# A change to a kernel

A Trainium2 kernel in Tile. Each change is traced through the code before it is run; then its result is given, and at the end why.

## The inputs

From the reference program:

~~~python
D_MODEL = 2048
BATCH = 1
SEQ = 256
DEPTH = 1
D_MIX = D_MODEL
RET_HEADS = 8
RET_DK = 128
RET_DV = 128
RET_QK_WIDTH = RET_HEADS * RET_DK
RET_WIDTH = RET_HEADS * RET_DV
RET_CHUNK = 128
SWA_HEADS = 16
SWA_KV_HEADS = 2
SWA_HEAD_DIM = 64
SWA_WIDTH = SWA_HEADS * SWA_HEAD_DIM
SWA_KV_WIDTH = SWA_KV_HEADS * SWA_HEAD_DIM
WINDOW = 128
MEM_LEN = 256
XA_HEADS = 4
XA_HEAD_DIM = D_MODEL // XA_HEADS
D_FF = 5632
ROPE_THETA = 10000.0
EPS = 1e-6
IN_SIZES = [RET_QK_WIDTH, RET_QK_WIDTH, RET_WIDTH, RET_WIDTH, SWA_WIDTH, SWA_KV_WIDTH, SWA_KV_WIDTH]
IN_COLS = sum(IN_SIZES)
IN_SPLITS = [int(v) for v in np.cumsum(IN_SIZES)[:-1]]
kernel_name = "hymba_retention_swa_macaron_block"
_drawn_inputs = setup_inputs
def setup_inputs(seed: int = 0) -> dict:
    key = jax.random.key(seed)
    ks = jax.random.split(key, 24)
    f32 = jnp.float32
    L, D = DEPTH, D_MODEL
    def w(k, shape, fan_in):
        return jax.random.normal(k, shape, f32) * (fan_in ** -0.5)
    def gain(k, shape):
        return 1.0 + 0.02 * jax.random.normal(k, shape, f32)
    return {
        "x": jax.random.normal(ks[0], (BATCH, SEQ, D), f32),
        "mem": jax.random.normal(ks[1], (BATCH, MEM_LEN, D), f32),
        "ffn1_norm": gain(ks[2], (L, D)),
        "ffn1_w_gate": w(ks[3], (L, D, D_FF), D),
        "ffn1_w_up": w(ks[4], (L, D, D_FF), D),
        "ffn1_w_down": w(ks[5], (L, D_FF, D), D_FF),
        "mix_norm": gain(ks[6], (L, D)),
        "w_in": w(ks[7], (L, D, IN_COLS), D),
        "ret_gn_gain": gain(ks[8], (L, RET_WIDTH)),
        "swa_sinks": 0.5 * jax.random.normal(ks[9], (L, SWA_HEADS), f32),
        "w_out": w(ks[10], (L, D_MIX, D), D_MIX),
        "xa_norm": gain(ks[11], (L, D)),
        "mem_norm": gain(ks[12], (L, D)),
        "xa_wq": w(ks[13], (L, D, D), D),
        "xa_wkv": w(ks[14], (L, D, 2 * D), D),
        "xa_wo": w(ks[15], (L, D, D), D),
        "ffn2_norm": gain(ks[16], (L, D)),
        "ffn2_w_gate": w(ks[17], (L, D, D_FF), D),
        "ffn2_w_up": w(ks[18], (L, D, D_FF), D),
        "ffn2_w_down": w(ks[19], (L, D_FF, D), D_FF),
        "final_norm": gain(ks[20], (D,)),
    }
def setup_inputs(seed=0):
    import zlib
    import numpy as np
    out = dict(_drawn_inputs(seed))
    spreads = {}
    factors = {'ffn1_norm': 5.414,
     'mix_norm': 3.41,
     'ret_gn_gain': 7.801,
     'swa_sinks': 62.656,
     'xa_norm': 8.0,
     'mem_norm': 8.0,
     'ffn2_norm': 7.964,
     'final_norm': 8.242}
    for name, (base, spread) in spreads.items():
        noise = np.random.default_rng([zlib.crc32(name.encode()), seed]).standard_normal(out[name].shape)
        drawn = base * np.exp(spread * noise) if base else spread * noise
        out[name] = __import__('jax').numpy.asarray(drawn.astype(out[name].dtype))
    for name, factor in factors.items():
        out[name] = (out[name] * factor).astype(out[name].dtype)
    return out
~~~

## The kernel

This version passes the check below.

~~~python
import math
from contextlib import ExitStack
import numpy as np
import concourse.bass as bass
import concourse.tile as tile
from concourse import mybir
from concourse.masks import make_identity
from concourse._compat import with_exitstack
F32 = mybir.dt.float32
F32R = mybir.dt.float32r
AF = mybir.ActivationFunctionType
ALU = mybir.AluOpType
AX = mybir.AxisListType
P = 128
S = 256
D = 2048
DFF = 5632
KD = D // P
RH = 8
SH = 16
EPS = 1e-6
NEG = -3.0e38
C_COSR, C_SINR, C_COSS, C_SINS, C_MASK, C_END = 0, 256, 512, 640, 768, 1024
G_FFN1, G_MIX, G_XA, G_MEM, G_FFN2, G_GN = 0, 16, 32, 48, 64, 80
LOOKAHEAD = 3
TAIL = 4
WARM = 12
FIRST = 8
SWA_EVERY = 5
@with_exitstack
def decoder_block(ctx: ExitStack, tc: tile.TileContext, a: dict, out: bass.AP):
    nc = tc.nc
    const = ctx.enter_context(tc.tile_pool(name="const", bufs=1))
    wpool = ctx.enter_context(tc.tile_pool(name="wpool", bufs=4))
    work = ctx.enter_context(tc.tile_pool(name="work", bufs=1))
    small = ctx.enter_context(tc.tile_pool(name="small", bufs=8))
    ps_acc = ctx.enter_context(tc.tile_pool(name="ps_acc", bufs=2, space=bass.MemoryType.PSUM))
    ps_tmp = ctx.enter_context(tc.tile_pool(name="ps_tmp", bufs=4, space=bass.MemoryType.PSUM))
    uid = [0]
    def nm(s):
        uid[0] += 1
        return f"{s}_{uid[0]}"
    def blk(dt=F32R):
        return work.tile([P, 4, 2, S], dt, tag="blk", name=nm("blk"), bufs=13)
    def t2k(dt=F32):
        return work.tile([P, 512], dt, tag="t2k", name=nm("t2k"), bufs=10)
    def tmp_ps(dt=F32):
        return ps_tmp.tile([P, 512], dt, tag="tmp", name=nm("tmp"))
    def sm(n, tag="sm"):
        return small.tile([P, n], F32, tag=tag, name=nm(tag))
    def copy(dst, src, **kw):
        return nc.scalar.activation(dst, src, AF.Copy, **kw)
    def halves(hi, lo, src):
        copy(hi, src)
        nc.vector.tensor_tensor(lo, src, hi, ALU.subtract)
    hT = [const.tile([P, 4, S], F32, tag=f"h{b}", name=f"h{b}") for b in range(4)]
    gains = const.tile([P, 88], F32, tag="gains", name="gains")
    ident = const.tile([P, P], F32, tag="ident", name="ident")
    identr = const.tile([P, P], F32R, tag="identr", name="identr")
    ctab = const.tile([P, C_END], F32, tag="ctab", name="ctab")
    sinks = const.tile([P, SH], F32, tag="sinks", name="sinks")
    mhalf = const.tile([P, 4], F32, tag="mhalf", name="mhalf")
    nc.scalar.dma_start(gains, a["gains"])
    make_identity(nc, ident)
    nc.vector.memset(mhalf, -0.5)
    nc.vector.tensor_copy(identr, ident)
    ones = const.tile([P, P], F32, tag="ones", name="ones")
    nc.vector.memset(ones, 1.0)
    warm = tmp_ps()
    for _ in range(WARM):
        nc.tensor.matmul(warm[:, :P], ident, ident, start=True, stop=True)
    st = {}
    units = []
    tasks = []
    clock = [0]
    def later(delay, fn):
        tasks.append((clock[0] + delay, len(tasks), fn))
    def when(ready, delay, fn):
        def attempt():
            if ready():
                fn()
            else:
                later(1, attempt)
        later(delay, attempt)
    def run_due():
        while True:
            due = [x for x in tasks if x[0] <= clock[0]]
            if not due:
                return
            x = min(due, key=lambda x: (x[0], x[1]))
            tasks.remove(x)
            x[2]()
    def run_until(ready):
        while not ready():
            x = min(tasks, key=lambda x: (x[0], x[1]))
            tasks.remove(x)
            x[2]()
    class Unit:
        def __init__(self, w, index, n, lhs, done, blocks, turned=False, per_half=False):
            self.w, self.n, self.lhs, self.done = w[index], n, lhs, done
            self.blocks, self.turned, self.per_half = list(blocks), turned, per_half
            units.append(self)
        def steps(self):
            per = 1024 // self.n
            out = [
                (self, b, range(i * per, (i + 1) * per), b * (4 // per) + i)
                for b in self.blocks
                for i in range(4 // per)
            ]
            return [x + (i == 0, i == len(out) - 1) for i, x in enumerate(out)]
    def load(w, piece, count):
        wf = wpool.tile([P, 2, 1024], F32, tag="wf", name=nm("wf"), bufs=3)
        nc.sync.dma_start(wf[:, :count, :], w[piece : piece + count].rearrange("c p n -> p c n"))
        return [wf[:, i, :] for i in range(count)]
    def split(wf, n, parts):
        wh, wl = (wpool.tile([P, 1024], F32R, tag=x, name=nm(x)) for x in ("wh", "wl"))
        for i in range(parts):
            cs = slice(i * 1024 // parts, (i + 1) * 1024 // parts)
            halves(wh[:, cs], wl[:, cs], wf[:, cs])
        return [x.rearrange("p (k n) -> p k n", n=n) for x in (wh, wl)]
    def pin():
        prev = {}
        for ins in nc.cur_bb.bb.instructions:
            if ins.engine in prev:
                tc.add_manual_dep(
                    ins, prev[ins.engine].name,
                    mybir.DependencyInfo(mybir.DependencyClass.NoSync, mybir.DependencyReason.DATA),
                    reason="program order",
                )
            prev[ins.engine] = ins
    def run_stream():
        steps = [x for u in units for x in u.steps()]
        steps[:FIRST] = [x for y in zip(steps[: FIRST // 2], steps[FIRST // 2 : FIRST]) for x in y]
        loaded = []
        for i in range(0, FIRST, 2):
            wf = wpool.tile([P, 2, 1024], F32, tag="wf", name=nm("wf"), bufs=3)
            cuts = (0, 512, 1024) if i == 0 else (0, 1024)
            for lo, hi in zip(cuts, cuts[1:]):
                load_x(i // 2, lo // S, hi // S)
                nc.sync.dma_start(wf[:, 0, lo:hi], steps[i][0].w[steps[i][3], :, lo:hi])
            nc.sync.dma_start(wf[:, 1, :], steps[i + 1][0].w[steps[i + 1][3]])
            loaded.extend(wf[:, j, :] for j in range(2))
        ready = {}
        nxt = [0]
        def prepare(upto):
            while nxt[0] < min(upto, len(steps)):
                at = nxt[0]
                if at == len(loaded):
                    u, piece = steps[at][0], steps[at][3]
                    two = at + 1 < len(steps) and steps[at + 1][0] is u and steps[at + 1][3] == piece + 1
                    loaded.extend(load(u.w, piece, 1 + two))
                ready[at] = split(loaded[at], steps[at][0].n, 2 if at == 0 else 1)
                nxt[0] += 1
        def by_tokens(u, acc, x, wh, wl, ks, t, first, last):
            ts = slice(t * P, (t + 1) * P)
            o = acc[:, t, : u.n]
            for i, k in enumerate(ks):
                three(
                    o, x[:, k, 0, ts], x[:, k, 1, ts], wh[:, i, :], wl[:, i, :],
                    first and i == 0, last and i == len(ks) - 1,
                )
        wide_first = [True]
        def by_weights(acc, x, wh, wl, first, last):
            wide = first or (wide_first[0] and not last)
            wide_first[0] = not wide
            def main_pass(closing):
                for k in range(4):
                    for f in range(2):
                        nc.tensor.matmul(
                            acc[:, f, :], wh[:, k, f * P : (f + 1) * P], x[:, k, :, :],
                            start=first and k == 0, stop=closing and k == 3,
                        )
            def low_pass():
                for k in range(4):
                    for f in range(2):
                        nc.tensor.matmul(
                            acc[:, f, :S], wl[:, k, f * P : (f + 1) * P], x[:, k, 0, :], start=False, stop=False
                        )
            if wide:
                main_pass(False)
                low_pass()
            else:
                low_pass()
                main_pass(last)
        held = []
        for at, (u, b, ks, _, first, last) in enumerate(steps):
            if at < FIRST:
                prepare(at + 1)
                run_due()
                prepare(at + 2)
            else:
                run_due()
                if at == FIRST:
                    pin()
                prepare(at + 1 + LOOKAHEAD)
            run_until(lambda: b in u.lhs)
            x = u.lhs[b]
            if first:
                u.acc = [ps_acc.tile([P, 2, 512], F32, tag="acc", name=nm("acc"))] * 2
                if u.per_half:
                    u.acc[1] = ps_acc.tile([P, 2, 512], F32, tag="acc", name=nm("acc"))
            wh, wl = ready.pop(at)
            if u.turned:
                by_weights(u.acc[0], x, wh, wl, first, last)
            else:
                for t in range(2):
                    y = (u, u.acc[t], x, wh, wl, ks, t, first, last)
                    if u.per_half and t == 1 and at >= len(steps) - TAIL:
                        held.append(y)
                    else:
                        by_tokens(*y)
            clock[0] += 1
            if last:
                if u.per_half:
                    u.done(u.acc[0], 0)
                    for y in held:
                        by_tokens(*y)
                    u.done(u.acc[1], 1)
                else:
                    u.done(u.acc[0])
        run_until(lambda: not tasks)
    def turn(src):
        tp = [tmp_ps() for _ in range(2)]
        for kk in range(4):
            for t in range(2):
                nc.tensor.transpose(
                    tp[kk // 2][:, (kk % 2) * S + t * P : (kk % 2) * S + (t + 1) * P], src(t, kk), ident
                )
        return tp
    def split_turned(tp, gcol):
        x = blk()
        for b in range(2):
            v = tp[b].rearrange("p (k s) -> p k s", k=2)
            if gcol is None:
                ks = slice(2 * b, 2 * b + 2)
                halves(x[:, ks, 0, :], x[:, ks, 1, :], v)
            else:
                gained(x[:, 2 * b : 2 * b + 2], v, gcol + 2 * b)
        return x
    def gained(x, v, gcol):
        for k in range(v.shape[1]):
            g = gains[:, gcol + k : gcol + k + 1]
            copy(x[:, k, 0, :], v[:, k, :], scale=g)
            nc.vector.scalar_tensor_tensor(x[:, k, 1, :], v[:, k, :], g, x[:, k, 0, :], ALU.mult, ALU.subtract)
    class Norm:
        def __init__(self, gcol, name):
            self.gcol = gcol
            self.blocks = {}
            self.rs = const.tile([P, 2], F32, tag=name, name=name)
            self.sums = self.rows = None
            self.left = 4
        def block(self, b, src):
            x = blk()
            k = 0
            for v in src:
                gained(x[:, k : k + v.shape[1]], v, self.gcol + 4 * b + k)
                k += v.shape[1]
            self.blocks[b] = x
        def stat(self, src):
            for v in src:
                for k in range(0, v.shape[1], 2):
                    y = t2k()
                    nc.scalar.activation(y.rearrange("p (k s) -> p k s", k=2), v[:, k : k + 2, :], AF.Square)
                    if self.sums is None:
                        self.sums = y
                    else:
                        nc.vector.tensor_tensor(self.sums, self.sums, y, ALU.add)
            self.left -= 1
            if self.left == 0:
                later(3, self.finish)
        def finish(self):
            tp = tmp_ps()
            for t in range(2):
                for i in range(2):
                    at = i * S + t * P
                    nc.tensor.matmul(
                        tp[:, t : t + 1], self.sums[:, at : at + P], ones[:, :1], start=i == 0, stop=i == 1
                    )
            ms = sm(2, "ms")
            nc.vector.tensor_scalar(ms, tp[:, :2], 1.0 / D, EPS, ALU.mult, ALU.add)
            nc.gpsimd.tensor_tensor(self.rs, ms, mhalf[:, :2], ALU.pow)
            later(3, self.spread)
        def spread(self):
            tp = tmp_ps()
            for t in range(2):
                rep = t2k()[:, :P]
                nc.vector.tensor_scalar(rep, ones, self.rs[:, t : t + 1], None, ALU.mult)
                nc.tensor.transpose(tp[:, t * P : (t + 1) * P], rep, ident)
            self.rows = work.tile([P, S], F32, tag="rows", name=nm("rows"), bufs=2)
            copy(self.rows, tp[:, :S])
        def scale(self, t):
            return self.rs[:, t : t + 1]
        def scale_turned(self, x):
            run_until(lambda: self.rows is not None)
            r = self.rows.rearrange("p (o s) -> p o s", o=1).broadcast_to([P, 2, S])
            nc.vector.tensor_tensor(x, x, r, ALU.mult)
    def total(acc):
        x = t2k().rearrange("p (f s) -> p f s", f=2)
        copy(x, acc[:, :, S:])
        nc.vector.tensor_tensor(x, acc[:, :, :S], x, ALU.add)
        return x
    def three(o, ah, al, bh, bl, start, stop):
        nc.tensor.matmul(o, ah, bh, start=start, stop=False)
        nc.tensor.matmul(o, ah, bl, start=False, stop=False)
        nc.tensor.matmul(o, al, bh, start=False, stop=stop)
    def add_to_h(j, acc, factor):
        v = hT[j // 2][:, 2 * (j % 2) : 2 * (j % 2) + 2, :]
        x = t2k().rearrange("p (f s) -> p f s", f=2)
        copy(x, acc[:, :, S:], scale=factor)
        nc.vector.tensor_tensor(v, v, x, ALU.add)
        nc.vector.scalar_tensor_tensor(v, acc[:, :, :S], factor, v, ALU.mult, ALU.add)
    def to_h(w, lhs, factor, blocks, norm=None, then=None):
        def done(acc, j):
            add_to_h(j, acc, factor)
            if norm is not None and j % 2 == 1:
                norm.block(j // 2, [hT[j // 2]])
                norm.stat([hT[j // 2]])
            if then is not None:
                then(j)
        for j in range(8):
            Unit(w, j, 256, lhs, lambda acc, j=j: done(acc, j), blocks, turned=True)
    def ffn(norm, w_gate, w_up, down):
        gated = {}
        made = {}
        acts = {}
        def gate_done(b, f):
            def done(acc):
                s = total(acc)
                def finish():
                    norm.scale_turned(s)
                    nc.scalar.activation(s, s, AF.Silu)
                    gated[b, f] = s
                when(lambda: norm.rows is not None, 1, finish)
            return done
        def up_done(b, f):
            def done(acc):
                s = total(acc)
                def finish():
                    norm.scale_turned(s)
                    nc.vector.tensor_tensor(s, s, gated.pop((b, f)), ALU.mult)
                    if f == 0:
                        made[b] = blk()
                    fs = slice(2 * f, 2 * f + 2)
                    halves(made[b][:, fs, 0, :], made[b][:, fs, 1, :], s)
                    if f == 1:
                        acts[b] = made[b]
                when(lambda: (b, f) in gated, 1, finish)
            return done
        for g, fbs in enumerate((range(0, 6), range(6, 11))):
            for b in fbs:
                for f in range(2):
                    Unit(w_gate, 2 * b + f, 256, norm.blocks, gate_done(b, f), range(4), turned=True)
                    Unit(w_up, 2 * b + f, 256, norm.blocks, up_done(b, f), range(4), turned=True)
            down(g, acts, fbs)
    n1 = Norm(G_FFN1, "n1")
    for b in range(4):
        later(2 * b, lambda b=b: n1.block(b, [hT[b]]))
        later(FIRST + b, lambda b=b: n1.stat([hT[b]]))
    def load_x(b, lo, hi):
        nc.sync.dma_start(hT[b][:, lo:hi, :], a["x"][b * P : (b + 1) * P, lo:hi, :])
    def load_tables():
        nc.sync.dma_start(ctab, a["ctab"])
        nc.sync.dma_start(sinks, a["sinks"])
    later(24, load_tables)
    nmix = Norm(G_MIX, "nmix")
    def near_mix(j):
        if j == 2:
            st["dmat"] = blk(F32).rearrange("p k c s -> p (k c) s")
            nc.sync.dma_start(st["dmat"], a["dmat"].rearrange("p (n s) -> p n s", n=RH))
    def ffn1_down(g, acts, fbs):
        if g == 0:
            to_h(a["ffn1_w_down"], acts, 0.5, fbs)
        else:
            to_h(a["ffn1_w_down"], acts, 0.5, fbs, nmix, near_mix)
    ffn(n1, a["ffn1_w_gate"], a["ffn1_w_up"], ffn1_down)
    mixT = {}
    def rope(x, t, nh, dst):
        c, s1, s2 = (
            ctab[:, at + t * 64 : at + t * 64 + w].rearrange("p (o d) -> p o d", o=1).broadcast_to([P, nh, w])
            for at, w in ((C_COSS, 64), (C_SINS, 32), (C_SINS + 32, 32))
        )
        r = t2k()[:, : nh * 64].rearrange("p (n d) -> p n d", n=nh)
        nc.vector.tensor_tensor(r[:, :, :32], x[:, :, 32:], s1, ALU.mult)
        nc.vector.tensor_tensor(r[:, :, 32:], x[:, :, :32], s2, ALU.mult)
        nc.vector.tensor_tensor(x, x, c, ALU.mult)
        nc.vector.tensor_tensor(dst, x, r, ALU.add)
    def scaled(acc, t, n, norm):
        x = t2k()
        copy(x[:, :n], acc[:, t, :n], scale=norm.scale(t))
        return x
    def skv_done(acc):
        box = blk().rearrange("p k c s -> p (k c s)")
        st["k"] = box[:, :1024].rearrange("p (g c s) -> p g c s", g=2, c=2)
        st["v"] = box[:, 1024:1536].rearrange("p (t c d) -> p t c d", t=2, c=2)
        kd = []
        for t in range(2):
            x = scaled(acc, t, 256, nmix)
            halves(st["v"][:, t, 0, :], st["v"][:, t, 1, :], x[:, P:S])
            r = t2k()[:, :S].rearrange("p (g c d) -> p g c d", g=2, c=2)
            rope(x[:, :P].rearrange("p (g d) -> p g d", g=2), t, 2, r[:, :, 0, :])
            nc.vector.tensor_copy(r[:, :, 1, :], r[:, :, 0, :])
            kd.append(r)
        def turned():
            tp = tmp_ps()
            for g in range(2):
                for t in range(2):
                    nc.tensor.transpose(
                        tp[:, g * S + t * P : g * S + (t + 1) * P], kd[t][:, g, :, :].rearrange("p c d -> p (c d)"),
                        ident,
                    )
            halves(st["k"][:, :, 0, :], st["k"][:, :, 1, :], tp.rearrange("p (g s) -> p g s", g=2))
        later(4, turned)
    def swa_group(g, t, heads, q, probs):
        nh = len(heads)
        nkey = (t + 1) * P
        per = S // nkey
        s = t2k()
        sv3 = s.rearrange("p (n k) -> p n k", n=nh)
        mask = ctab[:, C_MASK + S - nkey : C_MASK + S].rearrange("p (o k) -> p o k", o=1).broadcast_to([P, per, nkey])
        for b in range(2):
            ps = tmp_ps().rearrange("p (n c k) -> p n c k", n=per, c=2)
            for n in range(per):
                nc.tensor.matmul(
                    ps[:, n, :, :], q[:, heads[b * per + n], t * P : (t + 1) * P], st["k"][:, g, :, :nkey],
                    start=True, stop=True,
                )
            sb = sv3[:, b * per : (b + 1) * per, :]
            nc.vector.scalar_tensor_tensor(sb, ps[:, :, 0, :], 64 ** -0.5, mask, ALU.mult, ALU.add)
            nc.vector.scalar_tensor_tensor(sb, ps[:, :, 1, :], 64 ** -0.5, sb, ALU.mult, ALU.add)
        h0 = g * 8 + heads[0]
        sk = sinks[:, h0 : h0 + nh]
        m, nmx, den, es = (sm(4, x)[:, :nh] for x in ("m", "nmx", "den", "es"))
        nc.vector.tensor_reduce(m, sv3, AX.X, ALU.max)
        nc.vector.tensor_tensor(m, m, sk, ALU.max)
        nc.vector.tensor_scalar(nmx, m, -1.0, None, ALU.mult)
        nc.vector.tensor_tensor(es, sk, m, ALU.subtract)
        for n in range(nh):
            nc.scalar.activation(sv3[:, n, :], sv3[:, n, :], AF.Exp, bias=nmx[:, n : n + 1], accum_out=den[:, n : n + 1])
        nc.scalar.activation(es, es, AF.Exp)
        nc.vector.tensor_tensor(den, den, es, ALU.add)
        nc.vector.reciprocal(den, den)
        nc.vector.tensor_tensor(
            sv3, sv3, den.rearrange("p (n o) -> p n o", o=1).broadcast_to([P, nh, nkey]), ALU.mult
        )
        def second():
            tp = tmp_ps()
            for n in range(4):
                nc.tensor.transpose(tp[:, n * P : (n + 1) * P], s[:, n * P : (n + 1) * P], ident)
            tv = tp.rearrange("p (n b s) -> p n b s", n=nh, b=t + 1)
            if not probs:
                if t == 0:
                    probs.append([t2k(F32R).rearrange("p (n s) -> p n s", n=4) for _ in range(2)])
                else:
                    x = blk().rearrange("p k c s -> p k (c s)").rearrange("p k (n s) -> p k n s", n=4)
                    probs.extend([x[:, 2 * kb, :, :], x[:, 2 * kb + 1, :, :]] for kb in range(2))
            ns = slice(heads[0] % 4, heads[0] % 4 + nh)
            for kb in range(t + 1):
                hi, lo = probs[kb]
                halves(hi[:, ns, :], lo[:, ns, :], tv[:, :, kb, :])
            if ns.stop == 4:
                later(3, lambda: swa_values(g, t, heads[-1] // 4, probs))
        later(5, second)
    def swa_values(g, t, u, probs):
        o = tmp_ps()
        for odd in range(2):
            od = o[:64, odd * S : (odd + 1) * S]
            for kb in range(t + 1):
                ph, pl = (x[:, odd::2, :] for x in probs[kb])
                vh, vl = (st["v"][:, kb, c, g * 64 : (g + 1) * 64] for c in range(2))
                three(od, vh, vl, ph, pl, kb == 0, kb == t)
        x = st["swa"][g][:, 2 * u : 2 * u + 2, :, t * P : (t + 1) * P]
        for odd in range(2):
            rows = slice(odd * 64, odd * 64 + 64)
            halves(x[rows, :, 0, :], x[rows, :, 1, :], o[:64, odd * S : (odd + 1) * S].rearrange("p (k s) -> p k s", k=2))
        st["swa_left"] -= 1
        if st["swa_left"] == 0:
            mixT[2], mixT[3] = st["swa"]
    def sq_done(g):
        def done(acc):
            if g == 0:
                st["swa"] = [blk() for _ in range(2)]
                st["swa_left"] = 8
            z = blk().rearrange("p k c s -> p (k c s)").rearrange("p (t n c d) -> p t n c d", t=2, n=8, c=2)
            q = blk().rearrange("p k c s -> p (k c) s")
            for t in range(2):
                x = scaled(acc, t, 512, nmix)
                r = t2k().rearrange("p (n d) -> p n d", n=8)
                rope(x.rearrange("p (n d) -> p n d", n=8), t, 8, r)
                halves(z[:, t, :, 0, :], z[:, t, :, 1, :], r)
            def turned(b):
                for n in (4 * b, 4 * b + 2):
                    tp = tmp_ps(F32R)
                    for i in range(2):
                        for t in range(2):
                            nc.tensor.transpose(
                                tp[:, i * S + t * P : i * S + (t + 1) * P],
                                z[:, t, n + i, :, :].rearrange("p c d -> p (c d)"), identr,
                            )
                    copy(q[:, n : n + 2, :], tp.rearrange("p (n s) -> p n s", n=2))
                probs = []
                for t, heads, p in (
                    (0, range(4 * b, 4 * b + 4), []),
                    (1, range(4 * b, 4 * b + 2), probs),
                    (1, range(4 * b + 2, 4 * b + 4), probs),
                ):
                    st["swa_at"] = max(st.get("swa_at", 0) + SWA_EVERY, clock[0] + 1)
                    later(st["swa_at"] - clock[0], lambda t=t, heads=tuple(heads), p=p: swa_group(g, t, heads, q, p))
            later(5, lambda: turned(0))
            later(6, lambda: turned(1))
        return done
    def rqk_done(g, which, f):
        def done(acc):
            x = total(acc)
            def finish():
                if "rot" not in st:
                    st["rot"] = ctab[:, C_COSR : C_COSR + 512].rearrange("p (c s) -> p c s", c=2)
                    nmix.scale_turned(st["rot"])
                if which == 0 and f == 0:
                    st["qk"] = blk(F32)
                qk = st["qk"]
                cos, sin = (
                    st["rot"][:, c, :].rearrange("p (o s) -> p o s", o=1).broadcast_to([P, 2, S]) for c in range(2)
                )
                r = t2k().rearrange("p (f s) -> p f s", f=2)
                nc.vector.tensor_tensor(r[:64], x[64:], sin[64:], ALU.mult)
                nc.vector.tensor_tensor(r[64:], x[:64], sin[:64], ALU.mult)
                nc.vector.tensor_tensor(x, x, cos, ALU.mult)
                nc.vector.tensor_tensor(qk[:, 2 * f : 2 * f + 2, which, :], x, r, ALU.add)
                if which == 1:
                    for i in (2 * f, 2 * f + 1):
                        later(2 + i % 2, lambda i=i: ret_scores(g, i, qk))
            later(1, finish)
        return done
    def ret_scores(g, i, qk):
        ps = tmp_ps()
        nc.tensor.matmul(ps[:, :S], qk[:, i, 1, :P], qk[:, i, 0, :], start=True, stop=True)
        nc.tensor.matmul(ps[:, S : S + P], qk[:, i, 1, P:], qk[:, i, 0, P:], start=True, stop=True)
        sT = t2k()
        dm = st["dmat"][:, g * 4 + i, :]
        nc.vector.tensor_tensor(sT[:, :S], ps[:, :S], dm, ALU.mult)
        nc.vector.tensor_tensor(sT[:, S : S + P], ps[:, S : S + P], dm[:, :P], ALU.mult)
        st["sT", g, i] = sT
    def rv_done(g):
        def done(acc):
            v = [scaled(acc, t, 512, nmix) for t in range(2)]
            st["ret"] = v
            def half(t):
                o = tmp_ps()
                for i in range(4):
                    sT = st["sT", g, i]
                    cols = slice(i * P, (i + 1) * P)
                    if t == 0:
                        nc.tensor.matmul(o[:, cols], sT[:, :P], v[0][:, cols], start=True, stop=True)
                    else:
                        nc.tensor.matmul(o[:, cols], sT[:, P:S], v[0][:, cols], start=True, stop=False)
                        nc.tensor.matmul(o[:, cols], sT[:, S : S + P], v[1][:, cols], start=False, stop=True)
                mv = sm(8, "mv")
                rs = sm(4, "gnr")
                ve = sm(4, "gnv")
                for i in range(4):
                    bs = sm(6, "bs")
                    nc.vector.bn_stats(bs, o[:, i * P : (i + 1) * P])
                    nc.vector.bn_aggr(mv[:, 2 * i : 2 * i + 2], bs)
                mv3 = mv.rearrange("p (n c) -> p n c", c=2)
                nc.vector.tensor_scalar(ve, mv3[:, :, 1], EPS, None, ALU.add)
                nc.gpsimd.tensor_tensor(rs, ve, mhalf, ALU.pow)
                for i in range(4):
                    cols = slice(i * P, (i + 1) * P)
                    nc.vector.tensor_scalar(
                        v[t][:, cols], o[:, cols], mv[:, 2 * i : 2 * i + 1], rs[:, i : i + 1],
                        ALU.subtract, ALU.mult,
                    )
            later(2, lambda: half(1))
            later(3, lambda: half(0))
        return done
    def rg_done(g):
        def done(acc):
            ret = st["ret"]
            for t in range(2):
                sg = t2k()
                nc.scalar.activation(sg, acc[:, t, :], AF.Silu, scale=nmix.scale(t))
                nc.vector.tensor_tensor(ret[t], ret[t], sg, ALU.mult)
            def turned():
                tp = turn(lambda t, kk: ret[t][:, kk * P : (kk + 1) * P])
                mixT[g] = split_turned(tp, G_GN + 4 * g)
            later(3, turned)
        return done
    Unit(a["w_in_skv"], 0, 256, nmix.blocks, skv_done, range(4))
    for g in range(2):
        Unit(a["w_in_sq"], g, 512, nmix.blocks, sq_done(g), range(4))
    for g in range(2):
        for which in range(2):
            for f in range(2):
                Unit(
                    a["w_in_rqk"], which * 4 + g * 2 + f, 256, nmix.blocks, rqk_done(g, which, f), range(4), turned=True
                )
        Unit(a["w_in_rvg"], g, 512, nmix.blocks, rv_done(g), range(4))
        Unit(a["w_in_rvg"], 2 + g, 512, nmix.blocks, rg_done(g), range(4))
    nxa = Norm(G_XA, "nxa")
    nmem = Norm(G_MEM, "nmem")
    keys, vals, xo = {}, {}, {}
    def mem_block(b):
        m = [t2k().rearrange("p (k s) -> p k s", k=2) for _ in range(2)]
        for i in range(2):
            nc.sync.dma_start(m[i], a["mem"][b * P : (b + 1) * P, 2 * i : 2 * i + 2, :])
        def made():
            nmem.block(b, m)
            nmem.stat(m)
        later(3, made)
    def out_done(j):
        if j % 2 == 1:
            nxa.stat([hT[j // 2]])
        if j == 1:
            for b in range(4):
                later(1 + 4 * b, lambda b=b: mem_block(b))
    to_h(a["w_out"], mixT, 1.0, (2, 3, 0, 1), None, out_done)
    def put_done(norm, dst, i, f, then=None):
        def done(acc):
            s = total(acc)
            def finish():
                norm.scale_turned(s)
                if f == 0:
                    dst[i] = blk()
                fs = slice(2 * f, 2 * f + 2)
                halves(dst[i][:, fs, 0, :], dst[i][:, fs, 1, :], s)
                if f == 1 and then is not None:
                    later(1, then)
            later(1, finish)
        return done
    def v_done(i):
        def done(acc):
            v = blk().rearrange("p k c s -> p (k c s)").rearrange("p (c t n) -> p c t n", c=2, t=2)
            for t in range(2):
                copy(v[:, 0, t, :], acc[:, t, :], scale=nmem.scale(t))
                nc.vector.scalar_tensor_tensor(
                    v[:, 1, t, :], acc[:, t, :], nmem.scale(t), v[:, 0, t, :], ALU.mult, ALU.subtract
                )
            vals[i] = v
            if i == 2:
                for b in range(4):
                    later(2 + 2 * b, lambda b=b: nxa.block(b, [hT[b]]))
        return done
    for i in range(4):
        for f in range(2):
            Unit(a["xa_wk"], 2 * i + f, 256, nmem.blocks, put_done(nmem, keys, i, f), range(4), turned=True)
    for i in range(4):
        Unit(a["xa_wv"], i, 512, nmem.blocks, v_done(i), range(4))
    xscale = 512 ** -0.5
    queries = {}
    def attend(i):
        q, k, v = queries[i], keys[i], vals[i]
        ps = tmp_ps()
        for t in range(2):
            ts = slice(t * P, (t + 1) * P)
            for d in range(4):
                three(
                    ps[:, t * S : (t + 1) * S], q[:, d, 0, ts], q[:, d, 1, ts], k[:, d, 0, :], k[:, d, 1, :],
                    d == 0, d == 3,
                )
        m, den = sm(2, "xm"), sm(2, "xden")
        p = t2k()
        nc.vector.tensor_reduce(m, ps.rearrange("p (t k) -> p t k", t=2), AX.X, ALU.max)
        nc.vector.tensor_scalar(m, m, -xscale, None, ALU.mult)
        for t in range(2):
            nc.scalar.activation(
                p[:, t * S : (t + 1) * S], ps[:, t * S : (t + 1) * S], AF.Exp,
                bias=m[:, t : t + 1], scale=xscale, accum_out=den[:, t : t + 1],
            )
        nc.vector.reciprocal(den, den)
        for t in range(2):
            ts = slice(t * S, (t + 1) * S)
            nc.vector.tensor_scalar(p[:, ts], p[:, ts], den[:, t : t + 1], None, ALU.mult)
        def probs():
            tq = tmp_ps()
            for mt in range(2):
                for t in range(2):
                    nc.tensor.transpose(
                        tq[:, mt * S + t * P : mt * S + (t + 1) * P], p[:, t * S + mt * P : t * S + (mt + 1) * P], ident
                    )
            ph, pl = (t2k(F32R) for _ in range(2))
            halves(ph, pl, tq)
            def values():
                o = [tmp_ps() for _ in range(2)]
                for d in range(4):
                    ds = slice(d * P, (d + 1) * P)
                    for mt in range(2):
                        ms = slice(mt * S, (mt + 1) * S)
                        three(
                            o[d // 2][:, (d % 2) * S : (d % 2) * S + S], v[:, 0, mt, ds], v[:, 1, mt, ds],
                            ph[:, ms], pl[:, ms], mt == 0, mt == 1,
                        )
                xo[i] = split_turned(o, None)
            later(1, values)
        later(2, probs)
    for i in range(4):
        for f in range(2):
            Unit(
                a["xa_wq"], 2 * i + f, 256, nxa.blocks,
                put_done(nxa, queries, i, f, lambda i=i: attend(i)), range(4), turned=True,
            )
    n2 = Norm(G_FFN2, "n2")
    to_h(a["xa_wo"], xo, 1.0, range(4), n2, lambda j: begin_ffn2(j))
    h = []
    parts = const.tile([P, 2, 5], F32, tag="parts", name="parts")
    frs = const.tile([P, 2], F32, tag="frs", name="frs")
    fgain = {}
    def turn_h(b):
        if b == 0:
            h.extend(blk(F32).rearrange("p k c s -> p (k c s)") for _ in range(2))
        tp = [tmp_ps() for _ in range(2)]
        for t in range(2):
            for k in range(4):
                nc.tensor.transpose(tp[t][:, k * P : (k + 1) * P], hT[b][:, k, t * P : (t + 1) * P], ident)
            copy(h[t][:, b * 512 : (b + 1) * 512], tp[t])
    def squares(part, src):
        junk = t2k()
        nc.scalar.activation(junk[:, : src.shape[-1]], src, AF.Square, accum_out=part)
    def ffn2_down(g, acts, fbs):
        for nb in range(4):
            if g == 0:
                Unit(a["ffn2_w_down"], nb, 512, acts, lambda acc, nb=nb: first_down(nb, acc), fbs)
            elif nb < 3:
                Unit(a["ffn2_w_down"], nb, 512, acts, lambda acc, nb=nb: last_down(nb, acc), fbs)
            else:
                Unit(a["ffn2_w_down"], nb, 512, acts, very_last, fbs, per_half=True)
    def add_down(acc, t, at, width, a0=0):
        hs = h[t][:, at : at + width]
        nc.vector.scalar_tensor_tensor(hs, acc[:, t, a0 : a0 + width], 0.5, hs, ALU.mult, ALU.add)
        return hs
    def first_down(nb, acc):
        for t in range(2):
            add_down(acc, t, nb * 512, 512)
    def last_down(nb, acc):
        for b in (2, 3) if nb == 2 else (nb,):
            fgain[b] = t2k()
            nc.sync.dma_start(fgain[b], a["final_norm"][:, b * 512 : (b + 1) * 512].broadcast_to([P, 512]))
        for t in range(2):
            hs = add_down(acc, t, nb * 512, 512)
            squares(parts[:, t, nb : nb + 1], hs)
            nc.vector.tensor_tensor(hs, hs, fgain[nb], ALU.mult)
    def very_last(acc, t):
        for c in range(2):
            hs = add_down(acc, t, 1536 + c * S, S, c * S)
            squares(parts[:, t, 3 + c : 4 + c], hs)
        rs = frs[:, t : t + 1]
        ms = sm(1, "ms")
        nc.vector.tensor_reduce(ms, parts[:, t, :], AX.X, ALU.add)
        nc.vector.tensor_scalar(ms, ms, 1.0 / D, EPS, ALU.mult, ALU.add)
        nc.gpsimd.tensor_tensor(rs, ms, mhalf[:, :1], ALU.pow)
        for b in (1, 0, 3, 2):
            o = t2k()
            hs = h[t][:, b * 512 : (b + 1) * 512]
            if b == 3:
                nc.vector.scalar_tensor_tensor(o, hs, rs, fgain[3], ALU.mult, ALU.mult)
            elif b == 1:
                nc.vector.tensor_scalar(o, hs, rs, None, ALU.mult)
            else:
                copy(o, hs, scale=rs)
            nc.sync.dma_start(out[t * P : (t + 1) * P, b * 512 : (b + 1) * 512], o)
    def begin_ffn2(j):
        if j == 7:
            for b in range(4):
                later(6 + 4 * b, lambda b=b: turn_h(b))
    ffn(n2, a["ffn2_w_gate"], a["ffn2_w_up"], ffn2_down)
    run_stream()
def _tables():
    f = np.float32
    pos = np.arange(S, dtype=f)
    cols = np.zeros((P, C_END), f)
    for d, cc, cs in ((128, C_COSR, C_SINR), (64, C_COSS, C_SINS)):
        inv = f(10000.0) ** (-np.arange(0, d, 2, dtype=f) / f(d))
        ang = pos[:, None] * inv[None, :]
        cos, sin = np.cos(ang), np.sin(ang)
        cos = np.concatenate([cos, cos], axis=1)
        if d == 128:
            cols[:, cc : cc + S] = cos.T
            cols[:, cs : cs + S] = np.concatenate([sin, -sin], axis=1).T
        else:
            sin = np.concatenate([-sin, sin], axis=1)
            cols[:, cc : cc + P] = np.concatenate([cos[:P], cos[P:]], axis=1)
            cols[:, cs : cs + P] = np.concatenate([sin[:P], sin[P:]], axis=1)
    q = np.arange(P)[:, None]
    k = np.arange(P)[None, :]
    cols[:, C_MASK : C_MASK + P] = np.where(k > q, 0.0, NEG)
    cols[:, C_MASK + P : C_MASK + S] = np.where(k <= q, 0.0, NEG)
    j = np.arange(P)[:, None].astype(np.float64)
    c = np.arange(S)[None, :].astype(np.float64)
    dmat = np.zeros((P, RH * S), f)
    for n in range(RH):
        lg = np.log1p(-np.exp2(-5.0 - n))
        dmat[:, n * S : (n + 1) * S] = np.where(c >= j, np.exp(np.maximum(c - j, 0.0) * lg), 0.0) * 128.0 ** -0.5
    return cols, dmat
def _pieces(w, n):
    k = 1024 // n
    return w.reshape(w.shape[0] // (k * P), k, P, w.shape[1] // n, n).transpose(3, 0, 2, 1, 4).reshape(
        w.shape[1] // n, -1, P, 1024
    )
def _turned(x):
    return x.T.reshape(4, 4, P, S).transpose(0, 2, 1, 3).reshape(4 * P, 4, S)
def kernel(**inputs):
    import concourse.bacc as _bacc
    from concourse.bass_utils import run_bass_kernel_spmd as _run
    x = {k: np.asarray(v) for k, v in inputs.items()}
    arrays = {
        "x": _turned(x["x"][0]),
        "mem": _turned(x["mem"][0]),
        "gains": np.concatenate(
            [x[n].reshape(-1, P) for n in ("ffn1_norm", "mix_norm", "xa_norm", "mem_norm", "ffn2_norm", "ret_gn_gain")]
        ).T,
        "sinks": np.broadcast_to(x["swa_sinks"].reshape(1, SH), (P, SH)),
        "final_norm": x["final_norm"].reshape(1, D),
    }
    arrays["ctab"], arrays["dmat"] = _tables()
    w = {n: x[n][0] for n in x if x[n].ndim == 3}
    for n in ("ffn1_w_gate", "ffn1_w_up", "ffn1_w_down", "w_out", "xa_wq", "xa_wo", "ffn2_w_gate", "ffn2_w_up"):
        arrays[n] = _pieces(w[n], 256)
    arrays["ffn2_w_down"] = _pieces(w["ffn2_w_down"], 512)
    arrays["w_in_rqk"] = _pieces(w["w_in"][:, :2048], 256)
    arrays["w_in_rvg"] = _pieces(w["w_in"][:, 2048:4096], 512)
    arrays["w_in_sq"] = _pieces(w["w_in"][:, 4096:5120], 512)
    arrays["w_in_skv"] = _pieces(w["w_in"][:, 5120:], 256)
    arrays["xa_wk"] = _pieces(w["xa_wkv"][:, :D], 256)
    arrays["xa_wv"] = _pieces(w["xa_wkv"][:, D:], 512)
    arrays = {f"in_{k}": np.ascontiguousarray(v) for k, v in arrays.items()}
    nc = _bacc.Bacc("TRN2", target_bir_lowering=False, num_devices=1)
    aps = {
        k[3:]: nc.dram_tensor(k, v.shape, mybir.dt.from_np(v.dtype), kind="ExternalInput").ap()
        for k, v in arrays.items()
    }
    out = nc.dram_tensor("out", (S, D), F32, kind="ExternalOutput").ap()
    with tile.TileContext(nc) as tc:
        decoder_block(tc, aps, out)
    r = _run(nc, [arrays], core_ids=[0])
    return r.results[0]["out"].reshape(1, S, D)
~~~

## The check

Each version is built for the chip and then run in the instruction-level simulator with its race detector on. The run must end, and the outputs must be finite and agree with the reference within bounds. A version can fail by a data race, a semaphore race, a deadlock, NaN or inf, wrong values, a read of memory that it has not written, or a refusal by the build. The simulator fills memory that was never written with NaN and refuses most reads of bytes that still belong to an earlier tile. Tile gives a tile its slot at its first write; tiles of one tag take their slots in the order in which the code first writes them, while other ready work may be reordered; a deadlock over slots is found when the kernel is built.

## Change 1, to the kernel above

~~~diff
--- before.py
+++ after.py
@@ -25,7 +25,7 @@
 LOOKAHEAD = 3
 TAIL = 4
 WARM = 12
-FIRST = 8
+FIRST = 16
 SWA_EVERY = 5
 @with_exitstack
 def decoder_block(ctx: ExitStack, tc: tile.TileContext, a: dict, out: bass.AP):
@@ -96,14 +96,14 @@
             tasks.remove(x)
             x[2]()
     class Unit:
-        def __init__(self, w, index, n, lhs, done, blocks, turned=False, per_half=False):
-            self.w, self.n, self.lhs, self.done = w[index], n, lhs, done
-            self.blocks, self.turned, self.per_half = list(blocks), turned, per_half
+        def __init__(self, w, index, n, lhs, done, blocks, turned=False, per_half=False, pair=False):
+            self.w, self.n, self.lhs, self.done = w[2 * index : 2 * index + 2] if pair else w[index], n, lhs, done
+            self.blocks, self.turned, self.per_half, self.pair = list(blocks), turned, per_half, pair
             units.append(self)
         def steps(self):
             per = 1024 // self.n
             out = [
-                (self, b, range(i * per, (i + 1) * per), b * (4 // per) + i)
+                (self, b, range(i * per, (i + 1) * per), b if self.pair else b * (4 // per) + i)
                 for b in self.blocks
                 for i in range(4 // per)
             ]
@@ -112,11 +112,24 @@
         wf = wpool.tile([P, 2, 1024], F32, tag="wf", name=nm("wf"), bufs=3)
         nc.sync.dma_start(wf[:, :count, :], w[piece : piece + count].rearrange("c p n -> p c n"))
         return [wf[:, i, :] for i in range(count)]
+    def load_pair(w, piece, cuts=(0, 1024)):
+        wf = wpool.tile([P, 2, 1024], F32, tag="wf", name=nm("wf"), bufs=3)
+        src = w[:, piece].rearrange("f p n -> p f n")
+        for lo, hi in zip(cuts, cuts[1:]):
+            nc.sync.dma_start(wf[:, :, lo:hi], src[:, :, lo:hi])
+        v = wf.rearrange("p f (k n) -> p k f n", n=S)
+        return [v[:, 2 * i : 2 * i + 2] for i in range(2)]
     def split(wf, n, parts):
         wh, wl = (wpool.tile([P, 1024], F32R, tag=x, name=nm(x)) for x in ("wh", "wl"))
-        for i in range(parts):
-            cs = slice(i * 1024 // parts, (i + 1) * 1024 // parts)
-            halves(wh[:, cs], wl[:, cs], wf[:, cs])
+        if len(wf.shape) == 4:
+            dst = [x.rearrange("p (k f n) -> p k f n", k=2, f=2) for x in (wh, wl)]
+            for i in range(parts):
+                ks = slice(i * 2 // parts, (i + 1) * 2 // parts)
+                halves(dst[0][:, ks], dst[1][:, ks], wf[:, ks])
+        else:
+            for i in range(parts):
+                cs = slice(i * 1024 // parts, (i + 1) * 1024 // parts)
+                halves(wh[:, cs], wl[:, cs], wf[:, cs])
         return [x.rearrange("p (k n) -> p k n", n=n) for x in (wh, wl)]
     def pin():
         prev = {}
@@ -132,14 +145,22 @@
         steps = [x for u in units for x in u.steps()]
         steps[:FIRST] = [x for y in zip(steps[: FIRST // 2], steps[FIRST // 2 : FIRST]) for x in y]
         loaded = []
-        for i in range(0, FIRST, 2):
-            wf = wpool.tile([P, 2, 1024], F32, tag="wf", name=nm("wf"), bufs=3)
+        for i in range(0, FIRST, 4):
             cuts = (0, 512, 1024) if i == 0 else (0, 1024)
             for lo, hi in zip(cuts, cuts[1:]):
-                load_x(i // 2, lo // S, hi // S)
-                nc.sync.dma_start(wf[:, 0, lo:hi], steps[i][0].w[steps[i][3], :, lo:hi])
-            nc.sync.dma_start(wf[:, 1, :], steps[i + 1][0].w[steps[i + 1][3]])
-            loaded.extend(wf[:, j, :] for j in range(2))
+                load_x(i // 4, lo // S, hi // S)
+                if i == 0:
+                    if lo == 0:
+                        wf = wpool.tile([P, 2, 1024], F32, tag="wf", name=nm("wf"), bufs=3)
+                        src = steps[0][0].w[:, steps[0][3]].rearrange("f p n -> p f n")
+                    nc.sync.dma_start(wf[:, :, lo:hi], src[:, :, lo:hi])
+            if i == 0:
+                v = wf.rearrange("p f (k n) -> p k f n", n=S)
+                both = [[v[:, 2 * j : 2 * j + 2] for j in range(2)]]
+            else:
+                both = [load_pair(steps[i][0].w, steps[i][3])]
+            both.append(load_pair(steps[i + 1][0].w, steps[i + 1][3]))
+            loaded.extend(both[j][h] for h in range(2) for j in range(2))
         ready = {}
         nxt = [0]
         def prepare(upto):
@@ -147,6 +168,9 @@
                 at = nxt[0]
                 if at == len(loaded):
                     u, piece = steps[at][0], steps[at][3]
+                    if u.pair:
+                        loaded.extend(load_pair(u.w, piece))
+                        continue
                     two = at + 1 < len(steps) and steps[at + 1][0] is u and steps[at + 1][3] == piece + 1
                     loaded.extend(load(u.w, piece, 1 + two))
                 ready[at] = split(loaded[at], steps[at][0].n, 2 if at == 0 else 1)
@@ -323,34 +347,40 @@
         gated = {}
         made = {}
         acts = {}
-        def gate_done(b, f):
+        def gate_done(b):
             def done(acc):
-                s = total(acc)
-                def finish():
-                    norm.scale_turned(s)
-                    nc.scalar.activation(s, s, AF.Silu)
-                    gated[b, f] = s
-                when(lambda: norm.rows is not None, 1, finish)
+                gated[b] = [t2k() for _ in range(2)]
+                for t in range(2):
+                    nc.scalar.activation(gated[b][t], acc[:, t, :], AF.Silu, scale=norm.scale(t))
             return done
-        def up_done(b, f):
+        def up_done(b):
             def done(acc):
-                s = total(acc)
-                def finish():
-                    norm.scale_turned(s)
-                    nc.vector.tensor_tensor(s, s, gated.pop((b, f)), ALU.mult)
-                    if f == 0:
-                        made[b] = blk()
-                    fs = slice(2 * f, 2 * f + 2)
-                    halves(made[b][:, fs, 0, :], made[b][:, fs, 1, :], s)
-                    if f == 1:
-                        acts[b] = made[b]
-                when(lambda: (b, f) in gated, 1, finish)
+                s = gated.pop(b)
+                box = blk(F32).rearrange("p k c s -> p (k c s)").rearrange("p (w b n) -> p w b n", w=2, b=4)
+                squares = box[:, 0].rearrange("p b (q t j) -> p q b t j", q=4, t=2)
+                for t in range(2):
+                    nc.vector.scalar_tensor_tensor(s[t], acc[:, t, :], norm.scale(t), s[t], ALU.mult, ALU.mult)
+                    nc.vector.transpose(squares[:, :, :, t, :], s[t].rearrange("p (q b j) -> p q b j", q=4, b=4))
+                later(1, lambda: move(b, box))
             return done
+        def move(b, box):
+            for i in range(4):
+                for j in range(4):
+                    nc.scalar.dma_start(box[32 * j : 32 * j + 32, 1, i, :], box[32 * i : 32 * i + 32, 0, j, :])
+            later(2, lambda: made(b, box))
+        def made(b, box):
+            x = blk()
+            for t in range(2):
+                src = box[:, 1].rearrange("p a (q t j) -> p q t a j", q=4, t=2)[:, :, t]
+                hi, lo = (
+                    x[:, :, c, t * P : (t + 1) * P].rearrange("p q (a j) -> p q a j", a=4) for c in range(2)
+                )
+                halves(hi, lo, src)
+            acts[b] = x
         for g, fbs in enumerate((range(0, 6), range(6, 11))):
             for b in fbs:
-                for f in range(2):
-                    Unit(w_gate, 2 * b + f, 256, norm.blocks, gate_done(b, f), range(4), turned=True)
-                    Unit(w_up, 2 * b + f, 256, norm.blocks, up_done(b, f), range(4), turned=True)
+                Unit(w_gate, b, 512, norm.blocks, gate_done(b), range(4), pair=True)
+                Unit(w_up, b, 512, norm.blocks, up_done(b), range(4), pair=True)
             down(g, acts, fbs)
     n1 = Norm(G_FFN1, "n1")
     for b in range(4):
~~~

### Trace

1. The diff, hunk by hunk.
   - `FIRST` goes from 8 to 16. It is used by `run_stream` and by `later(FIRST + b, lambda b=b: n1.stat([hT[b]]))`.
   - `Unit` gains `pair`: `w[2 * index : 2 * index + 2]`, with the piece index becoming `b`.
   - `load_pair` fills a `wf` tile `[P, 2, 1024]` and returns two 4-D views. `split` gains a 4-D branch on `wh`/`wl`.
   - The `run_stream` preamble loads eight pairs and the four x blocks. `prepare` gains a pair branch.
   - `ffn` moves gate and up from `turned` units of n=256 to token-major units of n=512. The scale now comes from `norm.scale(t)`. The product is transposed on VectorE, moved by sixteen DMAs per block, then split into `acts[b]`.

2. Weight indexing. For b=0, `w[0:2]` has shape [2, 4, P, 1024], and `w[:, piece]` rearranges to [P, 2, 1024]. The view `p k f n` is [P, 4, 2, 256], and each half is [P, 2, 2, 256]. `split` writes it densely as (k f n), so `n=512` gives `wh[:, i, :]` as f=0 then f=1, which is 512 consecutive output columns. For b=10 the slice is 20:22 of 22. With `parts` 2, ks is 0:1 then 1:2. This is right.

3. Order of `loaded`. At i=0, steps 0 to 3 are gate block 0 half 0, up half 0, gate half 1, up half 1. `both[j][h] for h in range(2) for j in range(2)` yields the same order. The middle trip i=8 gives x block 2 and pairs for piece 2. The last trip i=12 gives block 3. `load_x(i // 4, ...)` covers 0 to 3, with cuts 0:2 and 2:4 at i=0 and 0:4 otherwise. The list is complete.

4. Can eight `wf` tiles over three slots lock? Tile index 3 waits for the gate block 0 tile, whose readers are the splits at 0 and 2. The split at 2 needs the `gains` and `hT[0]` loads through the pinned order, since `n1.block(0)` is traced ahead of it, and `hT[0]` is issued earlier on the sync queue. Tile index 4 comes after `load_x(2, ...)` and needs the splits at 1 and 3. Each wait points to work fed by earlier loads, so no cycle appears.

5. PSUM. Gate and up are open together: two `acc` tiles of two banks each, plus four `tmp` banks, make eight. Each `acc[:, t, :512]` is one full 2 KiB bank, so one token half's opening matmul cannot clear the other's bits. The Trainium skill's PSUM page gives the clear as one bank by the quadrants written. This holds.

6. The transpose path. `squares` indexes box half 0 as b, then n=(q t j), and the VectorE transpose works on 32×32 blocks, as the Trainium skill's VectorE page says. Before the move, partition 32i+r, block b, q, t, j holds token t·128+32i+j and feature 128q+32b+r. The DMA takes source rows 32i, block j to destination rows 32j, block i. Partition 32j+r then carries feature 128q+32j+r, and block a carries tokens 32a onward. `made` writes `t * P + 32a + j`. The layout agrees, and every byte of box half 1 is written, since i and j run over all 16 pairs. The later `def made` rebinds `made = {}`, and only the function is used.

7. Which write supplies `norm.scale(t)`? The removed lines held `when(lambda: norm.rows is not None, 1, finish)`, a guard that delayed use of the norm. The new `gate_done` runs at once: `nc.scalar.activation(gated[b][t], acc[:, t, :], AF.Silu, scale=norm.scale(t))`, reading `self.rs[:, t : t + 1]`. The only writer is in `finish`: `nc.gpsimd.tensor_tensor(self.rs, ms, mhalf[:, :2], ALU.pow)`.

8. By the clock for `n1`: a unit of n=512 has 4 blocks × 2 = 8 steps. The zip of steps 0..7 with 8..15 puts the last gate step at at=14 and the last up step at at=15. `clock[0] += 1` precedes the call, so `gate_done(0)` is traced at clock 15 and `up_done(0)` at 16, before the next `run_due`.

9. The stats: `later(FIRST + b, ...)` was called at clock 0, so they fall due at 16, 17, 18 and 19. The fourth sets `left` to 0 and schedules `finish` three later, at clock 22. `run_due` at at=14 and at=15 takes only tasks due at 14 and 15 or before. So no write of `n1.rs` has been issued when the gate reads it.

10. Could `run_until` bring `finish` forward? It pops tasks only while `b in u.lhs` is false. Block b is made by the task due at 2b and is first needed at step 4b (0, 4, 8, 12). By step 12, block 3, due at 6, exists. No task is popped early. Could Tile wait for the later writer instead? Its dependencies follow the traced access history, so a read traced before a write orders the write after it, not before. The tile tagged "n1" has no slot yet either, as a slot comes with the first write, and `bufs=1` with its own tag means no earlier contents.

11. Other norms. `n2.stat` runs at the last `xa_wo` unit and finishes three steps later, while its first gate unit needs eight steps, so `n2.rs` is written before it is read. `blk` peak in ffn2 is four norm blocks, two `h`, five acts, one box and one new x: 13 of 13, which fits. The fault is confined to `n1`, block 0.

12. Weighing. Loading, layout and slots close. The first met and certain fault is the scale read at clock 15, seven steps ahead of its only writer at clock 22, on every schedule. NaN in the gate would be a consequence of that read of unwritten bytes. The forecast is a read of never-written memory, in `gate_done(0)` of the first ffn.

Verdict before the run: it reads memory that it has not written, or goes out of bounds (chance of passing: 4 in 100).

### Result

The version read memory that it had not written, or went out of bounds.

~~~text
RuntimeError: Attempt to read data for sbuf tensor n1_105 (id: 17) accessed memory that's uninitialized
~~~

## Trying a fix

Steps 7 to 9 found this fault: the message's `n1_105` is the tile tagged "n1", `n1.rs`, read at clock 15 and first written at 22. One repair is to trace `finish` by clock 14; starting the four stats at `FIRST // 2` does so and keeps the direct scale.

~~~diff
--- before.py
+++ after.py
@@ -386,5 +386,5 @@
     for b in range(4):
         later(2 * b, lambda b=b: n1.block(b, [hT[b]]))
-        later(FIRST + b, lambda b=b: n1.stat([hT[b]]))
+        later(FIRST // 2 + b, lambda b=b: n1.stat([hT[b]]))
     def load_x(b, lo, hi):
         nc.sync.dma_start(hT[b][:, lo:hi, :], a["x"][b * P : (b + 1) * P, lo:hi, :])
~~~

The stats fall due at clocks 8 to 11 and `finish` at 14, one clock before `gate_done(0)`. The x block 3 load waits only for splits up to step 6, all traced before these stats, so the pinned order gains no cycle. Sums and gate tiles stay well within ten `t2k` slots. The remaining risk is the VectorE transpose and the move, which the first fault may have hidden; the layout in step 6 holds. Chance of passing: 85 in 100.

The patched version passed the check.

The run confirms that tracing `finish` at clock 14, before `gate_done(0)` at 15, cures the fault, and that the transpose, the moves and the slots work in the simulator; the patched version was not run on a chip. No line of the change is given up. The stats' squares now enter the pinned first sixteen steps, ahead of later weight splits. Deferring `gate_done` and `up_done` behind a readiness test would be another place to mend, but it was not run: as both read `acc` directly, the two `acc` tiles would stay occupied until the deferred reads unless they are first copied out, as `total` did.

## Why change 1 failed

The deciding rule comes from the code and the message: a read issued before its tile's only write gets unwritten bytes. Before the change the first gate unit also ended before `finish` (clock 7 against 14), but the `when` guard held the use of `norm.rows` back, and `scale_turned` has its own `run_until`. A chip would likewise scale by bytes that the kernel has not yet written (inferred, not run).

The trace in hindsight. Steps 7 to 9 decided it: the lost guard, the clock of the read and the clock of the write. Recounted, those clocks hold, and step 10's block times (due at 2b, needed at 4b) rule out an early pop by `run_until`. The patched version leaves the transpose, the sixteen moves, the weight pairs and the slot counts of steps 2 to 6 and 11 as they were, so its run settles those doubts for the simulator.

To carry over. When a change replaces a deferred use guarded by a readiness test with an immediate one in a clock-scheduled emitter, compute the clock of the first read and of the only write, and check that the write is issued first.
